# A change to a kernel

A Trainium2 kernel in Tile. Each change is traced through the code before it is run; then its result is given, and at the end why.

## The inputs

From the reference program:

~~~python
D_MODEL = 2048
BATCH = 1
SEQ = 1024
DEPTH = 1
DEC_BATCH = 1
DEC_SEQ = 512
PAST_LEN = 128
MIX_WIDTH = D_MODEL
HEAD_DIM = 128
ATTN_WIDTH = MIX_WIDTH // 2
N_HEADS = ATTN_WIDTH // HEAD_DIM
N_KV = 2
GROUP = N_HEADS // N_KV
KV_WIDTH = N_KV * HEAD_DIM
WINDOW = 128
BLOCK = 128
ROPE_THETA = 10000.0
GMLP_WIDTH = MIX_WIDTH - ATTN_WIDTH
GMLP_HEAD_DIM = 128
N_GMLP_HEADS = GMLP_WIDTH // GMLP_HEAD_DIM
CHUNK = 128
PLE_DIM = 256
EPS = 1e-6
IN_SPLITS = (
    ATTN_WIDTH,
    ATTN_WIDTH + KV_WIDTH,
    ATTN_WIDTH + 2 * KV_WIDTH,
    2 * ATTN_WIDTH + 2 * KV_WIDTH,
    2 * ATTN_WIDTH + 2 * KV_WIDTH + GMLP_WIDTH,
    2 * ATTN_WIDTH + 2 * KV_WIDTH + 2 * GMLP_WIDTH,
)
IN_WIDTH = 2 * ATTN_WIDTH + 2 * KV_WIDTH + 3 * GMLP_WIDTH
kernel_name = "hymba_window_gqa_gmlp_sandwich_ple_encoder"
_drawn_inputs = setup_inputs
def setup_inputs(seed: int = 0) -> dict:
    key = jax.random.key(seed)
    ks = jax.random.split(key, 16)
    f = jnp.float32
    nrm = jax.random.normal
    return {
        "x_prompt": nrm(ks[0], (BATCH, SEQ, D_MODEL), f),
        "x_sample": nrm(ks[1], (DEC_BATCH, DEC_SEQ, D_MODEL), f),
        "p_prompt": nrm(ks[2], (DEPTH, BATCH, SEQ, PLE_DIM), f),
        "p_sample": nrm(ks[3], (DEPTH, DEC_BATCH, DEC_SEQ, PLE_DIM), f),
        "pre_norm_g": 1.0 + 0.05 * nrm(ks[4], (DEPTH, D_MODEL), f),
        "w_in": nrm(ks[5], (DEPTH, D_MODEL, IN_WIDTH), f) * D_MODEL ** -0.5,
        "attn_sink": 0.5 * nrm(ks[6], (DEPTH, N_HEADS), f),
        "gmlp_ln_g": 1.0 + 0.05 * nrm(ks[7], (DEPTH, GMLP_WIDTH), f),
        "gmlp_ln_b": 0.02 * nrm(ks[8], (DEPTH, GMLP_WIDTH), f),
        "gmlp_ws": nrm(ks[9], (DEPTH, N_GMLP_HEADS, CHUNK, CHUNK), f) * CHUNK ** -0.5,
        "gmlp_bs": 1.0 + 0.05 * nrm(ks[10], (DEPTH, N_GMLP_HEADS, CHUNK), f),
        "w_out": nrm(ks[11], (DEPTH, MIX_WIDTH, D_MODEL), f) * MIX_WIDTH ** -0.5,
        "post_norm_g": 1.0 + 0.05 * nrm(ks[12], (DEPTH, D_MODEL), f),
        "w_pe": nrm(ks[13], (DEPTH, PLE_DIM, D_MODEL), f) * PLE_DIM ** -0.5,
        "w_pg": nrm(ks[14], (DEPTH, D_MODEL, D_MODEL), f) * D_MODEL ** -0.5,
    }
def setup_inputs(seed=0):
    import zlib
    import numpy as np
    out = dict(_drawn_inputs(seed))
    spreads = {}
    factors = {'attn_sink': 8.0, 'gmlp_ln_b': 6.411}
    for name, (base, spread) in spreads.items():
        noise = np.random.default_rng([zlib.crc32(name.encode()), seed]).standard_normal(out[name].shape)
        drawn = base * np.exp(spread * noise) if base else spread * noise
        out[name] = __import__('jax').numpy.asarray(drawn.astype(out[name].dtype))
    for name, factor in factors.items():
        out[name] = (out[name] * factor).astype(out[name].dtype)
    return out
~~~

## The kernel

This version passes the check below. Lines that stand in the diff are not repeated here, as marked.

~~~python
# ... lines 1 to 3 stand in the diff
from concourse import mybir
from concourse.masks import make_identity
from concourse._compat import with_exitstack
F32 = mybir.dt.float32
F32R = mybir.dt.float32r
AF = mybir.ActivationFunctionType
ALU = mybir.AluOpType
P = 128
D = 2048
KT = D // P
T = 512
NQ = T // P
# ... lines 16 to 37 stand in the diff
        return psum.tile([P, T], F32, tag="ps", name=name)
    ident = const.tile([P, P], F32, tag="ident", name="ident")
    make_identity(nc, ident)
    ones = const.tile([P, P], F32, tag="ones", name="ones")
    nc.vector.memset(ones, 1.0)
    nhalf = const.tile([P, NQ], F32, tag="nhalf", name="nhalf")
    nc.vector.memset(nhalf, -0.5)
    pre_sb = const.tile([P, KT], F32, tag="pre", name="pre_sb")
    nc.sync.dma_start(out=pre_sb, in_=pre_g)
    late = {}
    def load_late():
        for name, src, shape in (("post", post_g, [P, KT]), ("sink", sink, [P, NH]),
                                 ("mask", mask, [P, 3 * P]), ("ws", wsT, [P, NH * P]),
                                 ("bs", bs, [P, NH * P])):
            t = const.tile(shape, F32, tag=name, name=f"{name}_sb")
            s = src if name not in ("sink", "bs") else src.partition_broadcast(P)
            nc.sync.dma_start(out=t, in_=s)
            late[name] = t
# ... lines 56 to 327 stand in the diff
                t = work(f"{nm}{r}_{hf}")
                nc.sync.dma_start(out=t, in_=src[:, hf * T:(hf + 1) * T].partition_broadcast(P))
# ... lines 330 to 432 stand in the diff
def _columns(w):
    n = w.shape[1] // P
    return w.reshape(KT, P, n, P).transpose(2, 1, 0, 3).reshape(n, P, KT * P)
def _groups(w):
    n = w.shape[1] // T
    return w.reshape(4, 4, P, n, T).transpose(3, 0, 2, 1, 4).reshape(4 * n, P, 4 * T)
def kernel(**inputs):
    import numpy as np
    import concourse.bacc as _bacc
    from concourse.bass_utils import run_bass_kernel_spmd as _run
    a = {k: np.asarray(v) for k, v in inputs.items()}
    xT = np.ascontiguousarray(np.concatenate([a["x_prompt"][0], a["x_sample"][0]], 0).T)
    pT = np.ascontiguousarray(np.concatenate([a["p_prompt"][0, 0], a["p_sample"][0, 0]], 0).T)
# ... lines 446 to 457 stand in the diff
    wall = np.ascontiguousarray(np.concatenate(parts, 0))
    e = np.arange(0, P, 2, dtype=np.float32) / np.float32(P)
    inv = (np.float32(1.0) / (10000.0 ** e.astype(np.float64)).astype(np.float32)).astype(np.float32)
    ang = (np.arange(1024, dtype=np.float32)[None, :] * inv[:, None]).astype(np.float64)
    c, s = np.cos(ang).astype(np.float32), np.sin(ang).astype(np.float32)
    cos = np.ascontiguousarray(np.concatenate([c, c], 0))
    sin = np.ascontiguousarray(np.concatenate([s, -s], 0))
    d = np.arange(P)[:, None] + P - np.arange(3 * P)[None, :]
    mask = np.where(np.abs(d) <= P, 0.0, -1e30).astype(np.float32)
    cn = np.ascontiguousarray
    arrays = {
        "xT": xT, "pT": pT, "wall": wall,
        "pre_g": cn(a["pre_norm_g"][0].reshape(KT, P).T),
        "post_g": cn(a["post_norm_g"][0].reshape(KT, P).T),
        "sink": cn(a["attn_sink"][0].reshape(1, NH)),
        "ln_g": cn(a["gmlp_ln_g"][0].reshape(1, 1024)),
        "ln_b": cn(a["gmlp_ln_b"][0].reshape(1, 1024)),
        "wsT": cn(a["gmlp_ws"][0].transpose(2, 0, 1).reshape(P, NH * P)),
        "bs": cn(a["gmlp_bs"][0].reshape(1, NH * P)),
        "cos": cos, "sin": sin, "mask": mask,
    }
    nc = _bacc.Bacc("TRN2", target_bir_lowering=False, num_devices=1)
    args = [nc.dram_tensor(n, v.shape, F32, kind="ExternalInput").ap() for n, v in arrays.items()]
    args.append(nc.dram_tensor("outT", (D, 3 * T), F32, kind="ExternalOutput").ap())
    with tile.TileContext(nc, schedule_with_timeline_sim=True) as tc:
        tile_encoder_layer(tc, *args)
    r = _run(nc, [arrays], core_ids=[0])
    o = np.asarray(r.results[0]["outT"]).T
    return cn(o[0:1024])[None], cn(o[1024:1536])[None]
~~~

## The check

Each version is built for the chip and then run in the instruction-level simulator with its race detector on. The run must end, and the outputs must be finite and agree with the reference within bounds. A version can fail by a data race, a semaphore race, a deadlock, NaN or inf, wrong values, a read of memory that it has not written, or a refusal by the build. The simulator fills memory that was never written with NaN and refuses most reads of bytes that still belong to an earlier tile. Tile gives a tile its slot at its first write; tiles of one tag take their slots in the order in which the code first writes them, while other ready work may be reordered; a deadlock over slots is found when the kernel is built.

## Change 1, to the kernel above

~~~diff
--- before.py
+++ after.py
@@ -1,3 +1,4 @@
+import heapq
 from contextlib import ExitStack
 import concourse.bass as bass
 import concourse.tile as tile
@@ -16,22 +17,52 @@
 NH = 8
 EPS = 1e-6
 SCALE = float(P) ** -0.5
-NSLOT = 52
+NQUAD = 13
 W_CHUNKS = 78
+class Line:
+    def __init__(self):
+        self.now = 0.0
+        self.jobs = []
+        self.count = 0
+    def spawn(self, gen, after=0.0):
+        self.count += 1
+        job = [gen, False]
+        heapq.heappush(self.jobs, (self.now + after, self.count, job))
+        return job
+    def _step(self):
+        due, c, job = heapq.heappop(self.jobs)
+        self.now = max(self.now, due)
+        try:
+            wait = next(job[0])
+            heapq.heappush(self.jobs, (self.now + wait, c, job))
+        except StopIteration:
+            job[1] = True
+    def spend(self, us):
+        self.now += us
+    def run_due(self):
+        while self.jobs and self.jobs[0][0] <= self.now:
+            self._step()
+    def finish(self, job):
+        while not job[1]:
+            self._step()
 @with_exitstack
 def tile_encoder_layer(ctx: ExitStack, tc: tile.TileContext, xT, pT, wall, pre_g, post_g, sink,
                        ln_g, ln_b, wsT, bs, cos, sin, mask, out):
     nc = tc.nc
     const = ctx.enter_context(tc.tile_pool(name="const", bufs=1))
-    rawp = ctx.enter_context(tc.tile_pool(name="rawp", bufs=2))
+    rawp = ctx.enter_context(tc.tile_pool(name="rawp", bufs=3))
     wp = ctx.enter_context(tc.tile_pool(name="wp", bufs=3))
-    slots = ctx.enter_context(tc.tile_pool(name="slots", bufs=NSLOT))
-    wk = ctx.enter_context(tc.tile_pool(name="wk", bufs=6))
-    att = ctx.enter_context(tc.tile_pool(name="att", bufs=3))
-    small = ctx.enter_context(tc.tile_pool(name="small", bufs=3))
+    quads = ctx.enter_context(tc.tile_pool(name="quads", bufs=NQUAD))
+    wk = ctx.enter_context(tc.tile_pool(name="wk", bufs=5))
+    att = ctx.enter_context(tc.tile_pool(name="att", bufs=2))
+    small = ctx.enter_context(tc.tile_pool(name="small", bufs=2))
     psum = ctx.enter_context(tc.tile_pool(name="psum", bufs=8, space=bass.MemoryType.PSUM))
-    def slot(name, dt=F32):
-        return slots.tile([P, T], dt, tag="slot", name=name)
+    ctx.enter_context(tc.manual_schedule(engines={mybir.EngineType.PE}))
+    line = Line()
+    def quad(name, dt=F32):
+        return quads.tile([P, 4, T], dt, tag="quad", name=name)
+    def pair(name):
+        return quad(f"{name}h", F32R), quad(f"{name}l", F32R)
     def work(name, dt=F32):
         return wk.tile([P, T], dt, tag="wk", name=name)
     def bank(name):
@@ -56,272 +87,329 @@
         t = const.tile([P, NH], F32, tag="nsink", name="nsink_sb")
         nc.vector.tensor_scalar(out=t, in0=late["sink"], scalar1=-1.0, scalar2=None, op0=ALU.mult)
         late["nsink"] = t
-    kT = {p: const.tile([P, 2, 640], F32R, tag=f"kT{p}", name=f"kT_{p}") for p in ("hi", "lo")}
-    v_sb = const.tile([P, 5, 256], F32, tag="v", name="v_sb")
+    kT = [const.tile([P, 2, 640], F32R, tag=f"kT{p}", name=f"kT_{p}") for p in "hl"]
+    v_sb = [const.tile([P, 5, 256], F32R, tag=f"v{p}", name=f"v_{p}") for p in "hl"]
     class Stream:
         def __init__(self):
             self.i = 0
             self.ready = []
-        def pull(self):
-            if self.i >= 3 * W_CHUNKS:
+            self.raws = []
+            self.total = 3 * W_CHUNKS * 2
+            self.loaded = 0
+        def load(self):
+            if self.loaded < self.total:
+                i = self.loaded
+                raw = rawp.tile([P, 1024], F32, tag="raw", name=f"raw{i}")
+                c, h = (i // 2) % W_CHUNKS, i % 2
+                nc.sync.dma_start(out=raw, in_=wall[c, :, h * 1024:(h + 1) * 1024])
+                self.raws.append(raw)
+                self.loaded += 1
+        def split(self):
+            if self.i >= self.total:
                 return
-            raw = rawp.tile([P, 2048], F32, tag="raw", name=f"raw{self.i}")
-            nc.sync.dma_start(out=raw, in_=wall[self.i % W_CHUNKS])
-            halves = []
-            for h in range(2):
-                s = raw[:, h * 1024:(h + 1) * 1024]
-                hi = wp.tile([P, 1024], F32R, tag="whi", name=f"whi{self.i}_{h}")
-                lo = wp.tile([P, 1024], F32R, tag="wlo", name=f"wlo{self.i}_{h}")
-                nc.scalar.activation(hi, s, AF.Copy)
-                nc.vector.tensor_tensor(out=lo, in0=s, in1=hi.bitcast(F32), op=ALU.subtract)
-                halves.append((hi, lo))
-            self.ready.append(halves)
+            if not self.raws:
+                self.load()
+            raw = self.raws.pop(0)
+            hi = wp.tile([P, 1024], F32R, tag="whi", name=f"whi{self.i}")
+            lo = wp.tile([P, 1024], F32R, tag="wlo", name=f"wlo{self.i}")
+            nc.scalar.activation(hi, raw, AF.Copy)
+            nc.vector.tensor_tensor(out=lo, in0=raw, in1=hi.bitcast(F32), op=ALU.subtract)
+            self.ready.append((hi, lo))
             self.i += 1
+            while len(self.raws) < 2 and self.loaded < self.total:
+                self.load()
         def next(self):
-            while len(self.ready) < 2 and self.i < 3 * W_CHUNKS:
-                self.pull()
+            while len(self.ready) < 2 and self.i < self.total:
+                self.split()
             return self.ready.pop(0)
     stream = Stream()
-    def mm3(ps, l, r, start, stop, **kw):
+    def mm3(ps, l, r, start, stop, us, **kw):
         nc.tensor.matmul(ps, lhsT=l[0], rhs=r[0], start=start, stop=False, **kw)
         nc.tensor.matmul(ps, lhsT=l[0], rhs=r[1], start=False, stop=False, **kw)
         nc.tensor.matmul(ps, lhsT=l[1], rhs=r[0], start=False, stop=stop, **kw)
-    def cut(pair, a, b):
-        return pair[0][:, a:b], pair[1][:, a:b]
-    def split(src, name, alloc=slot):
-        hi, lo = alloc(f"{name}h", F32R), alloc(f"{name}l", F32R)
-        nc.scalar.activation(hi, src, AF.Copy)
-        nc.vector.tensor_tensor(out=lo, in0=src, in1=hi.bitcast(F32), op=ALU.subtract)
-        return hi, lo
+        line.spend(3 * us)
+    def cut(pr, a, b):
+        return pr[0][:, a:b], pr[1][:, a:b]
+    def tile_of(prs, k):
+        pr = prs[k // 4]
+        return pr[0][:, k % 4, :], pr[1][:, k % 4, :]
+    def split_to(src, dst):
+        nc.scalar.activation(dst[0], src, AF.Copy)
+        nc.vector.tensor_tensor(out=dst[1], in0=src, in1=dst[0].bitcast(F32), op=ALU.subtract)
     def column(acts, name):
-        w = stream.next()
         ps = bank(f"ps_{name}")
         for k in range(KT):
+            if k % 8 == 0:
+                w = stream.next()
             a = (k % 8) * P
-            mm3(ps, cut(w[k // 8], a, a + P), acts[k], k == 0, k == KT - 1)
+            mm3(ps, cut(w, a, a + P), tile_of(acts, k), k == 0, k == KT - 1, 0.213)
+            line.run_due()
         return ps
-    def group(acts, name):
+    def group(acts, name, need=None):
         pss = [bank(f"ps_{name}{c}") for c in range(4)]
-        for ch in range(4):
-            w = stream.next()
-            for k in range(ch * 4, ch * 4 + 4):
-                for c in range(4):
-                    a = (k % 2) * 512 + c * P
-                    mm3(pss[c], cut(w[(k % 4) // 2], a, a + P), acts[k], k == 0, k == KT - 1)
+        for k in range(KT):
+            if k % 2 == 0:
+                w = stream.next()
+            if need is not None:
+                need(k)
+            for c in range(4):
+                a = (k % 2) * 512 + c * P
+                mm3(pss[c], cut(w, a, a + P), tile_of(acts, k), k == 0, k == KT - 1, 0.213)
+            line.run_due()
         return pss
     def rstd_of(acc, name, n=NQ):
         ps = bank(f"ps_ss_{name}")
         for t in range(n):
             nc.tensor.matmul(ps[:, t:t + 1], lhsT=acc[:, t * P:(t + 1) * P], rhs=ones[:, 0:1],
                              start=True, stop=True)
-        col = small.tile([P, NQ], F32, tag="rstd", name=f"rstd_{name}")
+        col = small.tile([P, NQ], F32, tag=f"rstd{n}", name=f"rstd_{name}")
         nc.vector.tensor_scalar(out=col[:, 0:n], in0=ps[:, 0:n], scalar1=1.0 / D, scalar2=EPS,
                                 op0=ALU.mult, op1=ALU.add)
         nc.gpsimd.tensor_tensor(out=col[:, 0:n], in0=col[:, 0:n], in1=nhalf[:, 0:n], op=ALU.pow)
         return col
-    def over_partitions(col, name, alloc):
+    def diag_of(col, name):
         dg = work(f"dg_{name}")
         nc.vector.tensor_tensor(out=dg.rearrange("p (t q) -> p t q", t=NQ),
                                 in0=ident.unsqueeze(1).broadcast_to([P, NQ, P]),
                                 in1=col.unsqueeze(2).broadcast_to([P, NQ, P]), op=ALU.mult)
+        return dg
+    def over_partitions(dg, name, b):
         ps = bank(f"ps_b_{name}")
         nc.tensor.matmul(ps, lhsT=ones, rhs=dg, start=True, stop=True)
-        b = alloc(f"rb_{name}")
+        line.spend(0.85)
         nc.scalar.activation(b, ps, AF.Copy)
-        return b
-    rB = {}
-    rcol = {}
-    acc_pool = ctx.enter_context(tc.tile_pool(name="accp", bufs=1))
-    def accum(acc, k, sq, eng):
-        if k == 0:
+    def accum(acc, first, sq, eng):
+        if first:
             eng.tensor_copy(out=acc, in_=sq)
         else:
             eng.tensor_tensor(out=acc, in0=acc, in1=sq, op=ALU.add)
-    def prep_h(r, todo, k0, k1):
-        if k0 == 0:
-            todo["h"] = []
-            todo["acc"] = acc_pool.tile([P, T], F32, tag="acc", name=f"accx{r}")
+    def prep_h(r, st, k0, k1):
         for k in range(k0, k1):
+            if k == 0:
+                st["h"] = []
+                st["acc"] = wk.tile([P, T], F32, tag="acc", name=f"accx{r}", bufs=1)
+            if k % 4 == 0:
+                st["h"].append(pair(f"h{r}_{k // 4}"))
             x = work(f"x{r}_{k}")
             nc.sync.dma_start(out=x, in_=xT[k * P:(k + 1) * P, r * T:(r + 1) * T])
-            hi, lo = slot(f"h{r}_{k}h", F32R), slot(f"h{r}_{k}l", F32R)
+            hi, lo = tile_of(st["h"], k)
             nc.scalar.activation(hi, x, AF.Copy, scale=pre_sb[:, k:k + 1])
             nc.vector.scalar_tensor_tensor(out=lo, in0=x, scalar=pre_sb[:, k:k + 1],
                                            in1=hi.bitcast(F32), op0=ALU.mult, op1=ALU.subtract)
-            todo["h"].append((hi, lo))
-            sq = work(f"sqx{r}_{k}")
-            nc.scalar.activation(sq, x, AF.Square)
-            accum(todo["acc"], k, sq, nc.gpsimd)
-    def prep_extra():
-        hx = []
-        acc = acc_pool.tile([P, P], F32, tag="accx", name="acc_ex", bufs=1)
-        for j in range(4):
-            x = work(f"xe{j}")
-            xv = x.rearrange("p (k t) -> p k t", k=4)
-            nc.sync.dma_start(out=xv, in_=xT[j * 512:(j + 1) * 512, T:T + P]
-                              .rearrange("(k p) t -> p k t", p=P))
-            hi, lo = slot(f"hx{j}h", F32R), slot(f"hx{j}l", F32R)
-            sq = work(f"sqe{j}")
-            nc.scalar.activation(sq, x, AF.Square)
-            for i in range(4):
-                k, s = 4 * j + i, slice(i * P, (i + 1) * P)
-                nc.scalar.activation(hi[:, s], x[:, s], AF.Copy, scale=pre_sb[:, k:k + 1])
-                nc.vector.scalar_tensor_tensor(out=lo[:, s], in0=x[:, s], scalar=pre_sb[:, k:k + 1],
-                                               in1=hi[:, s].bitcast(F32), op0=ALU.mult, op1=ALU.subtract)
-                hx.append((hi[:, s], lo[:, s]))
-                accum(acc, k, sq[:, s], nc.gpsimd)
-        return hx, acc
-    def rope(src, c, s, dsts, name, n):
+            nc.scalar.activation(x, x, AF.Square)
+            accum(st["acc"], k == 0, x, nc.gpsimd)
+    def prep_extra(st, j):
+        if j == 0:
+            st["hx"] = pair("hx")
+            st["accx"] = wk.tile([P, P], F32, tag="accx", name="acc_ex", bufs=1)
+        x = work(f"xe{j}")
+        nc.sync.dma_start(out=x.rearrange("p (k t) -> p k t", k=4),
+                          in_=xT[j * 512:(j + 1) * 512, T:T + P].rearrange("(k p) t -> p k t", p=P))
+        hi, lo = st["hx"][0][:, j, :], st["hx"][1][:, j, :]
+        for i in range(4):
+            k, s = 4 * j + i, slice(i * P, (i + 1) * P)
+            nc.scalar.activation(hi[:, s], x[:, s], AF.Copy, scale=pre_sb[:, k:k + 1])
+            nc.vector.scalar_tensor_tensor(out=lo[:, s], in0=x[:, s], scalar=pre_sb[:, k:k + 1],
+                                           in1=hi[:, s].bitcast(F32), op0=ALU.mult, op1=ALU.subtract)
+        nc.scalar.activation(x, x, AF.Square)
+        for i in range(4):
+            accum(st["accx"], 4 * j + i == 0, x[:, i * P:(i + 1) * P], nc.gpsimd)
+    def rope(src, c, s, dst, name, n):
         a, b = work(f"ra_{name}"), work(f"rb_{name}")
         nc.vector.tensor_tensor(out=a[:, 0:n], in0=src, in1=c, op=ALU.mult)
         nc.vector.tensor_tensor(out=b[0:64, 0:n], in0=src[64:128], in1=s[64:128], op=ALU.mult)
         nc.vector.tensor_tensor(out=b[64:128, 0:n], in0=src[0:64], in1=s[0:64], op=ALU.mult)
-        nc.gpsimd.tensor_tensor(out=a[:, 0:n], in0=a[:, 0:n], in1=b[:, 0:n], op=ALU.add)
-        hi, lo = dsts
-        nc.scalar.activation(hi, a[:, 0:n], AF.Copy)
-        nc.vector.tensor_tensor(out=lo, in0=a[:, 0:n], in1=hi.bitcast(F32), op=ALU.subtract)
-    def block(r, cur, nxt):
+        nc.vector.tensor_tensor(out=a[:, 0:n], in0=a[:, 0:n], in1=b[:, 0:n], op=ALU.add)
+        split_to(a[:, 0:n], dst)
+    def block(r, st, nxt):
         if r == 0:
-            prep_h(0, cur, 0, 1)
-            stream.pull()
-            prep_h(0, cur, 1, KT)
-            hx, acc_ex = prep_extra()
+            for j in range(4):
+                prep_h(0, st, 4 * j, 4 * j + 1)
+                prep_extra(st, j)
+                prep_h(0, st, 4 * j + 1, 4 * j + 4)
         elif r == 1:
-            for p in ("hi", "lo"):
+            for p in range(2):
                 nc.vector.tensor_copy(out=kT[p][:, :, 0:256], in_=kT[p][:, :, 384:640].bitcast(F32))
-            nc.gpsimd.tensor_copy(out=v_sb[:, 0:2, :], in_=v_sb[:, 3:5, :])
-        acts = cur["h"]
+                nc.gpsimd.tensor_copy(out=v_sb[p][:, 0:2, :], in_=v_sb[p][:, 3:5, :].bitcast(F32))
+        h = st["h"]
         t0 = 1 if r == 1 else 0
         nk = T - t0 * P
         ps_k = [bank(f"ps_k{r}_{i}") for i in range(2)]
         ps_v = [bank(f"ps_v{r}_{i}") for i in range(2)]
         ps_x = bank("ps_x") if r == 0 else None
-        for ch in range(4):
-            w = stream.next()
-            for k in range(4 * ch, 4 * ch + 4):
-                a = (k % 2) * 512
-                wt = w[(k % 4) // 2]
-                for i in range(2):
-                    mm3(ps_k[i][:, 0:nk], cut(wt, a + i * P, a + (i + 1) * P),
-                        cut(acts[k], t0 * P, T), k == 0, k == KT - 1)
-                for t in range(t0, NQ):
-                    mm3(ps_v[t // 2][:, (t % 2) * 256:(t % 2) * 256 + 256],
-                        cut(acts[k], t * P, (t + 1) * P), cut(wt, a + 256, a + 512),
-                        k == 0 and (t % 2 == 0 or t == t0), k == KT - 1, skip_group_check=True)
-                if r == 0:
-                    mm3(ps_x, hx[k], cut(wt, a, a + 512), k == 0, k == KT - 1)
+        for k in range(KT):
+            if k % 2 == 0:
+                w = stream.next()
+            a = (k % 2) * 512
+            act = tile_of(h, k)
+            for i in range(2):
+                mm3(ps_k[i][:, 0:nk], cut(w, a + i * P, a + (i + 1) * P), cut(act, t0 * P, T),
+                    k == 0, k == KT - 1, nk / 2400.)
+            for t in range(t0, NQ):
+                mm3(ps_v[t // 2][:, (t % 2) * 256:(t % 2) * 256 + 256],
+                    cut(act, t * P, (t + 1) * P), cut(w, a + 256, a + 512),
+                    k == 0 and (t % 2 == 0 or t == t0), k == KT - 1, 0.109, skip_group_check=True)
+            if r == 0:
+                hx = st["hx"]
+                s = slice((k % 4) * P, (k % 4 + 1) * P)
+                mm3(ps_x, [hx[p][:, k // 4, s] for p in range(2)], cut(w, a, a + 512),
+                    k == 0, k == KT - 1, 0.213)
+            line.run_due()
         if r == 0:
             load_late()
-        rc = rstd_of(cur["acc"], f"pre{r}")
-        rb = over_partitions(rc, f"pre{r}", lambda n: wk.tile([P, T], F32, tag="rb", name=n, bufs=1))
-        pos = T if r == 1 else 0
-        cs = []
-        for nm, src in (("cos", cos), ("sin", sin)):
-            t = wk.tile([P, T], F32, tag=nm, name=f"{nm}{r}", bufs=1)
-            nc.sync.dma_start(out=t, in_=src[:, pos:pos + T])
-            nc.vector.tensor_tensor(out=t, in0=t, in1=rb, op=ALU.mult)
-            cs.append(t)
+        rb = wk.tile([P, T], F32, tag="rb", name=f"rb{r}", bufs=1)
+        cs = [wk.tile([P, T], F32, tag=nm, name=f"{nm}{r}", bufs=1) for nm in ("cos", "sin")]
+        shared = {}
         k0 = 256 if r == 1 else 0
-        for i in range(2):
-            rope(ps_k[i][:, 0:nk], cs[0][:, t0 * P:T], cs[1][:, t0 * P:T],
-                 [kT[p][:, i, k0:k0 + nk] for p in ("hi", "lo")], f"k{r}_{i}", nk)
-        for t in range(t0, NQ):
-            nc.scalar.activation(v_sb[:, t + (1 if r == 1 else 0), :],
-                                 ps_v[t // 2][:, (t % 2) * 256:(t % 2) * 256 + 256], AF.Copy,
-                                 scale=rc[:, t:t + 1])
-        if r == 0:
-            rx = rstd_of(acc_ex, "ex", 1)
-            nc.scalar.activation(v_sb[:, 4, :], ps_x[:, 256:512], AF.Copy, scale=rx[:, 0:1])
-            kx = work("kx")
-            nc.scalar.activation(kx[:, 0:256], ps_x[:, 0:256], AF.Copy, scale=rx[:, 0:1])
-            ps_t = bank("ps_kxt")
+        def finish_kv():
+            yield 3.0
+            rc = shared["rc"] = rstd_of(st["acc"], f"pre{r}")
+            dg = diag_of(rc, f"pre{r}")
+            vs = [(t, t + (1 if r == 1 else 0), ps_v[t // 2][:, (t % 2) * 256:(t % 2) * 256 + 256],
+                   rc[:, t:t + 1]) for t in range(t0, NQ)]
+            if r == 0:
+                rx = rstd_of(st["accx"], "ex", 1)
+                vs.append((4, 4, ps_x[:, 256:512], rx[:, 0:1]))
+            for t, b, src, sc in vs:
+                v = work(f"v{r}_{t}")
+                nc.scalar.activation(v[:, 0:256], src, AF.Copy, scale=sc)
+                split_to(v[:, 0:256], [x[:, b, :] for x in v_sb])
+            yield 4.0
+            over_partitions(dg, f"pre{r}", rb)
+            pos = T if r == 1 else 0
+            for t, src in zip(cs, (cos, sin)):
+                nc.sync.dma_start(out=t, in_=src[:, pos:pos + T])
+                nc.vector.tensor_tensor(out=t, in0=t, in1=rb, op=ALU.mult)
             for i in range(2):
-                nc.tensor.transpose(ps_t[:, i * P:(i + 1) * P], kx[:, i * P:(i + 1) * P], ident)
-            ct = work("cos_ex")
-            nc.sync.dma_start(out=ct[:, 0:P], in_=cos[:, T:T + P])
-            nc.sync.dma_start(out=ct[:, P:2 * P], in_=sin[:, T:T + P])
-            for i in range(2):
-                rope(ps_t[:, i * P:(i + 1) * P], ct[:, 0:P], ct[:, P:2 * P],
-                     [kT[p][:, i, 512:640] for p in ("hi", "lo")], f"kx{i}", P)
-        mix = [None] * KT
+                rope(ps_k[i][:, 0:nk], cs[0][:, t0 * P:T], cs[1][:, t0 * P:T],
+                     [x[:, i, k0:k0 + nk] for x in kT], f"k{r}_{i}", nk)
+            if r == 0:
+                kx = work("kx")
+                nc.scalar.activation(kx[:, 0:256], ps_x[:, 0:256], AF.Copy, scale=rx[:, 0:1])
+                yield 3.0
+                ps_t = bank("ps_kxt")
+                for i in range(2):
+                    nc.tensor.transpose(ps_t[:, i * P:(i + 1) * P], kx[:, i * P:(i + 1) * P], ident)
+                ct = work("cos_ex")
+                nc.sync.dma_start(out=ct[:, 0:P], in_=cos[:, T:T + P])
+                nc.sync.dma_start(out=ct[:, P:2 * P], in_=sin[:, T:T + P])
+                for i in range(2):
+                    rope(ps_t[:, i * P:(i + 1) * P], ct[:, 0:P], ct[:, P:2 * P],
+                         [x[:, i, 512:640] for x in kT], f"kx{i}", P)
+        kv_job = line.spawn(finish_kv())
+        mix = [None] * 4
         qb0 = 1 if r == 1 else 0
         nkb = 4 if r == 2 else 5
-        def attend(i, q, sga):
-            g = i // 4
-            nm = small.tile([P, NQ], F32, tag="nm", name=f"nm{r}_{i}")
-            sm = small.tile([P, NQ], F32, tag="sm", name=f"sm{r}_{i}")
-            es = small.tile([P, NQ], F32, tag="es", name=f"es{r}_{i}")
-            ps_, spans = [], []
-            for n in range(NQ):
-                b0, b1 = max(0, qb0 + n - 1), min(nkb, qb0 + n + 2)
-                m0 = (b0 - (qb0 + n - 1)) * P
-                w = (b1 - b0) * P
-                s = bank(f"ps_s{r}_{i}_{n}")
-                mm3(s[:, 0:w], cut(q, n * P, (n + 1) * P),
-                    [kT[p][:, g, b0 * P:b1 * P] for p in ("hi", "lo")], True, True)
-                p = att.tile([P, 384], F32, tag="p", name=f"p{r}_{i}_{n}", bufs=5)
+        def attend(g, n, q):
+            nm = small.tile([P, 4], F32, tag="nm", name=f"nm{r}_{g}_{n}")
+            sm = small.tile([P, 4], F32, tag="sm", name=f"sm{r}_{g}_{n}")
+            es = small.tile([P, 4], F32, tag="es", name=f"es{r}_{g}_{n}")
+            b0, b1 = max(0, qb0 + n - 1), min(nkb, qb0 + n + 2)
+            m0 = (b0 - (qb0 + n - 1)) * P
+            w = (b1 - b0) * P
+            ps_ = []
+            for i in range(4):
+                hd = 4 * g + i
+                s = bank(f"ps_s{r}_{hd}_{n}")
+                mm3(s[:, 0:w], [x[:, i, n * P:(n + 1) * P] for x in q],
+                    [x[:, g, b0 * P:b1 * P] for x in kT], True, True, w / 2400.)
+                p = att.tile([P, 384], F32, tag="p", name=f"p{r}_{hd}_{n}", bufs=6)
                 nc.vector.tensor_tensor_reduce(out=p[:, 0:w], in0=s[:, 0:w],
                                                in1=late["mask"][:, m0:m0 + w], op0=ALU.add, op1=ALU.min,
-                                               scale=-SCALE, scalar=late["nsink"][:, i:i + 1],
-                                               accum_out=nm[:, n:n + 1])
-                nc.scalar.activation(p[:, 0:w], p[:, 0:w], AF.Exp, scale=-1.0, bias=nm[:, n:n + 1],
-                                     accum_out=sm[:, n:n + 1])
+                                               scale=-SCALE, scalar=late["nsink"][:, hd:hd + 1],
+                                               accum_out=nm[:, i:i + 1])
+                nc.scalar.activation(p[:, 0:w], p[:, 0:w], AF.Exp, scale=-1.0, bias=nm[:, i:i + 1],
+                                     accum_out=sm[:, i:i + 1])
                 ps_.append(p)
-                spans.append((b0, b1))
-            nc.scalar.activation(es, nm, AF.Exp, bias=late["sink"][:, i:i + 1])
+                yield 1.5
+            nc.vector.tensor_tensor(out=es, in0=nm, in1=late["sink"][:, 4 * g:4 * g + 4], op=ALU.add)
+            nc.scalar.activation(es, es, AF.Exp)
             nc.vector.tensor_tensor(out=sm, in0=sm, in1=es, op=ALU.add)
             nc.vector.reciprocal(out=sm, in_=sm)
-            o = bank(f"ps_o{r}_{i}")
+            for i in range(4):
+                nc.vector.tensor_scalar(out=ps_[i][:, 0:w], in0=ps_[i][:, 0:w],
+                                        scalar1=sm[:, i:i + 1], scalar2=None, op0=ALU.mult)
+            yield 5.0
+            pts = []
+            for b in range(b1 - b0):
+                tp = bank(f"ps_t{r}_{g}_{n}_{b}")
+                for i in range(4):
+                    nc.tensor.transpose(tp[:, i * P:(i + 1) * P], ps_[i][:, b * P:(b + 1) * P], ident)
+                line.spend(0.43)
+                pt = [att.tile([P, T], F32R, tag=f"pt{x}", name=f"pt{x}{r}_{g}_{n}_{b}") for x in "hl"]
+                split_to(tp, pt)
+                pts.append(pt)
+                if b < b1 - b0 - 1:
+                    yield 1.0
+            yield 3.0
+            o = bank(f"ps_o{r}_{g}_{n}")
+            for b in range(b0, b1):
+                mm3(o, [x[:, b, g * P:(g + 1) * P] for x in v_sb], pts[b - b0], b == b0, b == b1 - 1, 0.213)
+            a = mix[g][:, :, n * P:(n + 1) * P]
+            nc.vector.tensor_tensor(out=a, in0=o.rearrange("p (i q) -> p i q", i=4), in1=a, op=ALU.mult)
+        jobs = []
+        for g in range(2):
+            sga = mix[g] = quad(f"mixa{r}_{g}")
+            for i in range(4):
+                ps = column(h, f"ga{r}_{4 * g + i}")
+                if g == 0 and i == 0:
+                    line.finish(kv_job)
+                nc.vector.tensor_tensor(out=sga[:, i, :], in0=ps, in1=rb, op=ALU.mult)
+            nc.scalar.activation(sga, sga, AF.Silu)
+            q = pair(f"q{r}_{g}")
+            for i in range(4):
+                ps = column(h, f"q{r}_{4 * g + i}")
+                rope(ps, cs[0], cs[1], [x[:, i, :] for x in q], f"q{r}_{4 * g + i}", T)
             for n in range(NQ):
-                b0, b1 = spans[n]
-                w = (b1 - b0) * P
-                p = ps_[n]
-                nc.vector.tensor_scalar(out=p[:, 0:w], in0=p[:, 0:w], scalar1=sm[:, n:n + 1],
-                                        scalar2=None, op0=ALU.mult)
-                tp = bank(f"ps_t{r}_{i}_{n}")
-                for b in range(b1 - b0):
-                    nc.tensor.transpose(tp[:, b * P:(b + 1) * P], p[:, b * P:(b + 1) * P], ident)
-                pt = att.tile([P, 384], F32, tag="pt", name=f"pt{r}_{i}_{n}")
-                nc.scalar.activation(pt[:, 0:w], tp[:, 0:w], AF.Copy)
-                for b in range(b0, b1):
-                    nc.tensor.matmul(o[:, n * P:(n + 1) * P], lhsT=v_sb[:, b, g * P:(g + 1) * P],
-                                     rhs=pt[:, (b - b0) * P:(b - b0 + 1) * P],
-                                     start=b == b0, stop=b == b1 - 1)
-            nc.vector.tensor_tensor(out=sga, in0=o, in1=sga, op=ALU.mult)
-            mix[i] = sga
-        def gate(ps, name, fn):
-            t = work(f"{name}_t")
-            nc.vector.tensor_tensor(out=t, in0=ps, in1=rb, op=ALU.mult)
-            return t
-        for j in range(NH // 2):
-            gts = []
-            for i in (2 * j, 2 * j + 1):
-                ps = column(acts, f"ga{r}_{i}")
-                t = gate(ps, f"ga{r}_{i}", AF.Silu)
-                gts.append(t)
-            sg = []
-            for i, t in zip((2 * j, 2 * j + 1), gts):
-                s = slot(f"sga{r}_{i}")
-                nc.scalar.activation(s, t, AF.Silu)
-                sg.append(s)
-            for i in (2 * j, 2 * j + 1):
-                ps = column(acts, f"q{r}_{i}")
-                q = [slot(f"q{p}{r}_{i}", F32R) for p in "hl"]
-                rope(ps, cs[0], cs[1], q, f"q{r}_{i}", T)
-                attend(i, q, sg[i - 2 * j])
-        vn = [[None, None] for _ in range(NQ)]
+                jobs.append(line.spawn(attend(g, n, q), 7.0 + 9.0 * n))
+        def up(hf):
+            gu = mix[2 + hf] = quad(f"gu{r}_{hf}")
+            for i in range(4):
+                ps = column(h, f"u{r}_{4 * hf + i}")
+                nc.vector.tensor_tensor(out=gu[:, i, :], in0=ps, in1=rb, op=ALU.mult)
+            nc.scalar.activation(gu, gu, AF.Gelu)
+        def gate(hf):
+            for i in range(4):
+                ps = column(h, f"gg{r}_{4 * hf + i}")
+                t = work(f"gg{r}_{4 * hf + i}")
+                nc.vector.tensor_tensor(out=t, in0=ps, in1=rb, op=ALU.mult)
+                nc.scalar.activation(t, t, AF.Silu)
+                g = mix[2 + hf][:, i, :]
+                nc.gpsimd.tensor_tensor(out=g, in0=g, in1=t, op=ALU.mult)
+        vn = [None, None]
+        def mixing(hf):
+            for i in range(4):
+                hd = 4 * hf + i
+                pm = bank(f"ps_m{r}_{hd}")
+                for t in range(NQ):
+                    nc.tensor.matmul(pm[:, t * P:(t + 1) * P], lhsT=vn[hf][:, t, i * P:(i + 1) * P],
+                                     rhs=late["ws"][:, hd * P:(hd + 1) * P], start=True, stop=True)
+                    line.spend(0.214)
+                m = work(f"m{r}_{hd}")
+                nc.vector.tensor_tensor(out=m.rearrange("p (t q) -> p t q", t=NQ),
+                                        in0=pm.rearrange("p (t q) -> p t q", t=NQ),
+                                        in1=late["bs"][:, hd * P:(hd + 1) * P].unsqueeze(1)
+                                        .broadcast_to([P, NQ, P]), op=ALU.add)
+                g = mix[2 + hf][:, i, :]
+                nc.gpsimd.tensor_tensor(out=g, in0=g, in1=m, op=ALU.mult)
+                yield 2.0
+        up(0)
         for hf in range(2):
             pss = [bank(f"ps_vg{r}_{hf}_{t}") for t in range(NQ)]
-            for ch in range(4):
-                w = stream.next()
-                for k in range(4 * ch, 4 * ch + 4):
-                    a = (k % 2) * 512
-                    for t in range(NQ):
-                        mm3(pss[t], cut(acts[k], t * P, (t + 1) * P),
-                            cut(w[(k % 4) // 2], a, a + 512), k == 0, k == KT - 1)
+            for k in range(KT):
+                if k % 2 == 0:
+                    w = stream.next()
+                a = (k % 2) * 512
+                for t in range(NQ):
+                    mm3(pss[t], cut(tile_of(h, k), t * P, (t + 1) * P), cut(w, a, a + 512),
+                        k == 0, k == KT - 1, 0.213)
+                line.run_due()
+            if hf == 0:
+                for j in jobs:
+                    line.finish(j)
+            vn[hf] = quad(f"vn{r}_{hf}")
             for t in range(NQ):
-                vn[t][hf] = slot(f"vn{r}_{t}_{hf}")
-                nc.scalar.activation(vn[t][hf], pss[t], AF.Gelu, scale=rc[:, t:t + 1])
+                nc.scalar.activation(vn[hf][:, t, :], pss[t], AF.Gelu, scale=shared["rc"][:, t:t + 1])
         lnw = []
         for nm, src in (("lng", ln_g), ("lnb", ln_b)):
             for hf in range(2):
@@ -330,103 +418,96 @@
                 lnw.append(t)
         mv = small.tile([P, NQ, 2], F32, tag="mv", name=f"mv{r}")
         for t in range(NQ):
-            st = small.tile([P, 2, 6], F32, tag="st", name=f"st{r}_{t}")
+            sb = small.tile([P, 2, 6], F32, tag="st", name=f"st{r}_{t}")
             for hf in range(2):
-                nc.vector.bn_stats(out=st[:, hf, :], in_=vn[t][hf])
-            nc.vector.bn_aggr(out=mv[:, t, :], in_=st)
+                nc.vector.bn_stats(out=sb[:, hf, :], in_=vn[hf][:, t, :])
+            nc.vector.bn_aggr(out=mv[:, t, :], in_=sb)
         rv = small.tile([P, NQ], F32, tag="rv", name=f"rv{r}")
         nc.vector.tensor_scalar(out=rv, in0=mv[:, :, 1], scalar1=EPS, scalar2=None, op0=ALU.add)
         nc.gpsimd.tensor_tensor(out=rv, in0=rv, in1=nhalf, op=ALU.pow)
         for hf in range(2):
             for t in range(NQ):
-                z = vn[t][hf]
+                z = vn[hf][:, t, :]
                 nc.vector.tensor_scalar(out=z, in0=z, scalar1=mv[:, t, 0:1], scalar2=rv[:, t:t + 1],
                                         op0=ALU.subtract, op1=ALU.mult)
                 nc.gpsimd.tensor_tensor(out=z, in0=z, in1=lnw[hf], op=ALU.mult)
                 nc.vector.tensor_tensor(out=z, in0=z, in1=lnw[2 + hf], op=ALU.add)
-        for hf in range(2):
-            gu = []
-            for i in range(4 * hf, 4 * hf + 4):
-                ps = column(acts, f"u{r}_{i}")
-                t = slot(f"gu{r}_{i}")
-                nc.vector.tensor_tensor(out=t, in0=ps, in1=rb, op=ALU.mult)
-                gu.append(t)
-            for t in gu:
-                nc.scalar.activation(t, t, AF.Gelu)
-            for i in range(4 * hf, 4 * hf + 4):
-                pm = bank(f"ps_m{r}_{i}")
-                for t in range(NQ):
-                    nc.tensor.matmul(pm[:, t * P:(t + 1) * P],
-                                     lhsT=vn[t][hf][:, (i % 4) * P:(i % 4 + 1) * P],
-                                     rhs=late["ws"][:, i * P:(i + 1) * P], start=True, stop=True)
-                m = work(f"m{r}_{i}")
-                nc.vector.tensor_tensor(out=m.rearrange("p (t q) -> p t q", t=NQ),
-                                        in0=pm.rearrange("p (t q) -> p t q", t=NQ),
-                                        in1=late["bs"][:, i * P:(i + 1) * P].unsqueeze(1)
-                                        .broadcast_to([P, NQ, P]), op=ALU.add)
-                g = gu[i % 4]
-                nc.gpsimd.tensor_tensor(out=g, in0=g, in1=m, op=ALU.mult)
-            for i in range(4 * hf, 4 * hf + 4):
-                ps = column(acts, f"gg{r}_{i}")
-                t = work(f"gg{r}_{i}")
-                nc.vector.tensor_tensor(out=t, in0=ps, in1=rb, op=ALU.mult)
-                nc.scalar.activation(t, t, AF.Silu)
-                nc.vector.tensor_tensor(out=gu[i % 4], in0=gu[i % 4], in1=t, op=ALU.mult)
-                mix[NH + i] = gu[i % 4]
-        mx = [split(mix[k], f"mx{r}_{k}") for k in range(KT)]
+        mj = line.spawn(mixing(0), 24.0)
+        gate(0)
+        line.finish(mj)
+        up(1)
+        mj = line.spawn(mixing(1), 5.0)
+        gate(1)
+        line.finish(mj)
+        mx = []
+        for j in range(4):
+            pr = pair(f"mx{r}_{j}")
+            for i in range(4):
+                split_to(mix[j][:, i, :], [x[:, i, :] for x in pr])
+            mx.append(pr)
         ys = []
-        accy = acc_pool.tile([P, T], F32, tag="acc", name=f"accy{r}")
+        accy = wk.tile([P, T], F32, tag="acc", name=f"accy{r}", bufs=1)
         def leave_y(ps, k):
-            y = slot(f"y{r}_{k}")
-            nc.scalar.activation(y, ps, AF.Copy, scale=late["post"][:, k:k + 1])
+            if k % 4 == 0:
+                ys.append(quad(f"y{r}_{k // 4}"))
+            nc.scalar.activation(ys[k // 4][:, k % 4, :], ps, AF.Copy, scale=late["post"][:, k:k + 1])
             sq = work(f"sqy{r}_{k}")
             nc.scalar.activation(sq, ps, AF.Square)
-            accum(accy, k, sq, nc.gpsimd)
-            ys.append(y)
+            accum(accy, k == 0, sq, nc.vector if k > 12 else nc.gpsimd)
         for k, ps in enumerate(group(mx, f"y{r}_")):
             leave_y(ps, k)
         for k in range(4, KT):
             leave_y(column(mx, f"y{r}_{k}"), k)
-        pp = []
+        pq = quad(f"pp{r}", F32R)
         for k in range(2):
             t = work(f"p{r}_{k}")
             nc.sync.dma_start(out=t, in_=pT[k * P:(k + 1) * P, r * T:(r + 1) * T])
-            pp.append(split(t, f"pp{r}_{k}"))
+            split_to(t, [pq[:, k, :], pq[:, 2 + k, :]])
+        ryb = wk.tile([P, T], F32, tag="rb", name=f"ryb{r}", bufs=1)
+        x2 = []
+        def norm_y():
+            yield 3.0
+            dg = diag_of(rstd_of(accy, f"post{r}"), f"post{r}")
+            yield 4.0
+            over_partitions(dg, f"post{r}", ryb)
+            for k in range(KT):
+                if k % 4 == 0:
+                    x2.append(pair(f"x2{r}_{k // 4}"))
+                x = work(f"xr{r}_{k}")
+                nc.sync.dma_start(out=x, in_=xT[k * P:(k + 1) * P, r * T:(r + 1) * T])
+                y = ys[k // 4][:, k % 4, :]
+                nc.gpsimd.tensor_tensor(out=y, in0=y, in1=ryb, op=ALU.mult)
+                nc.vector.tensor_tensor(out=x, in0=x, in1=y, op=ALU.add)
+                split_to(x, tile_of(x2, k))
+        nj = line.spawn(norm_y())
         pe = []
-        for c in range(2):
-            w = stream.next()
-            for j in range(8):
-                ps = bank(f"ps_pe{r}_{8 * c + j}")
-                for k in range(2):
-                    a = (j % 4) * 256 + k * P
-                    mm3(ps, cut(w[j // 4], a, a + P), pp[k], k == 0, k == 1)
-                t = slot(f"pe{r}_{8 * c + j}")
-                nc.scalar.activation(t, ps, AF.Copy)
-                pe.append(t)
-        ry = rstd_of(accy, f"post{r}")
-        ryb = over_partitions(ry, f"post{r}", work)
-        x2 = []
-        for k in range(KT):
-            x = work(f"xr{r}_{k}")
-            nc.sync.dma_start(out=x, in_=xT[k * P:(k + 1) * P, r * T:(r + 1) * T])
-            nc.gpsimd.tensor_tensor(out=ys[k], in0=ys[k], in1=ryb, op=ALU.mult)
-            nc.vector.tensor_tensor(out=x, in0=x, in1=ys[k], op=ALU.add)
-            x2.append(split(x, f"x2{r}_{k}"))
+        for j in range(16):
+            if j % 4 == 0:
+                w = stream.next()
+                pe.append(quad(f"pe{r}_{j // 4}"))
+            ps = bank(f"ps_pe{r}_{j}")
+            for k in range(2):
+                a = (j % 4) * 256 + k * P
+                mm3(ps, cut(w, a, a + P), [pq[:, k, :], pq[:, 2 + k, :]], k == 0, k == 1, 0.213)
+            line.run_due()
+            nc.scalar.activation(pe[-1][:, j % 4, :], ps, AF.Copy)
+        line.finish(nj)
         def leave(ps, k):
             s = work(f"sg{r}_{k}")
             nc.scalar.activation(s, ps, AF.Sigmoid)
-            nc.vector.tensor_tensor(out=s, in0=s, in1=pe[k], op=ALU.mult)
-            nc.gpsimd.tensor_tensor(out=s, in0=s, in1=x2[k][1].bitcast(F32), op=ALU.add)
-            nc.vector.tensor_tensor(out=s, in0=s, in1=x2[k][0].bitcast(F32), op=ALU.add)
+            nc.vector.tensor_tensor(out=s, in0=s, in1=pe[k // 4][:, k % 4, :], op=ALU.mult)
+            hi, lo = tile_of(x2, k)
+            nc.gpsimd.tensor_tensor(out=s, in0=s, in1=lo.bitcast(F32), op=ALU.add)
+            nc.vector.tensor_tensor(out=s, in0=s, in1=hi.bitcast(F32), op=ALU.add)
             nc.sync.dma_start(out=out[k * P:(k + 1) * P, r * T:(r + 1) * T], in_=s)
         for k, ps in enumerate(group(x2, f"pg{r}_")):
             leave(ps, k)
         for k in range(4, KT):
             leave(column(x2, f"pg{r}_{k}"), k)
-            if nxt is not None and k - 4 < 10:
+            if nxt is not None and k < 12:
                 prep_h(r + 1, nxt, k - 4, k - 3)
         if nxt is not None:
-            prep_h(r + 1, nxt, 10, KT)
+            prep_h(r + 1, nxt, 8, KT)
     state = [{}, {}, {}]
     for r in range(3):
         block(r, state[r], state[r + 1] if r < 2 else None)
@@ -446,12 +527,8 @@
     w_in, w_out, w_pe, w_pg = a["w_in"][0], a["w_out"][0], a["w_pe"][0], a["w_pg"][0]
     q, ga = _columns(w_in[:, 0:1024]), _columns(w_in[:, 1536:2560])
     u, gg = _columns(w_in[:, 2560:3584]), _columns(w_in[:, 4608:5632])
-    parts = [_groups(w_in[:, 1024:1536])]
-    for j in range(4):
-        parts += [ga[2 * j:2 * j + 2], q[2 * j:2 * j + 2]]
-    parts.append(_groups(w_in[:, 3584:4608]))
-    for j in range(2):
-        parts += [u[4 * j:4 * j + 4], gg[4 * j:4 * j + 4]]
+    parts = [_groups(w_in[:, 1024:1536]), ga[0:4], q[0:4], ga[4:8], q[4:8], u[0:4],
+             _groups(w_in[:, 3584:4608]), gg[0:4], u[4:8], gg[4:8]]
     parts += [_groups(w_out[:, 0:512]), _columns(w_out[:, 512:])]
     parts.append(w_pe.reshape(2, P, 2, 8, P).transpose(2, 1, 3, 0, 4).reshape(2, P, 2048))
     parts += [_groups(w_pg[:, 0:512]), _columns(w_pg[:, 512:])]
~~~

### Trace

**Step 1. Hunks.**
- Hunk 1 adds `import heapq`.
- Hunk 2 adds `Line`, a build-time clock that steps generators. `slots` (52 × 2 KiB) becomes `quads` (13 × 8 KiB); `rawp`, `wk`, `att`, `small` depths change; PE order becomes manual.
- Hunk 3 splits `v_sb` into hi/lo F32R, streams half chunks, turns K/V finishing, attention, mixing and `norm_y` into jobs, and makes attention run per (group, query block) with four heads.
- Hunk 4 re-indexes the layer norm, re-tiles `mx`, `ys`, `pe`, `x2`, and moves prefetch to `k < 12`.
- Hunk 5 reorders `wall`.

**Step 2. Does it fit?** Bytes per partition:
- quads: 13 × 8192 = 106496.
- wk: 5 × 2048 + 2048 (acc) + 512 (accx) + 3 × 2048 = 18944.
- rawp: 12288. wp: 6 × 4096 = 24576.
- att: 6 × 1536 + 4 × 2048 = 17408.
- const: 512 + 512 + 1536 + 4096 + 4096 + kT 10240 + v 10240 + about 208 = 31440.
- small: about 176 × 2 = 352.

The sum is 211504. The Trainium skill's SBUF page gives 224 KiB less 16 KiB of descriptor scratch, about 208 KiB. About 1.5 KiB remains. Rounding tiny tiles to 32 bytes keeps it inside; rounding them to 128 bytes would add about 2.1 KiB and overflow. Nothing printed settles the rounding, so a residual risk stays.

**Step 3. Does the weight order match?** Consumption: K/V 4 chunks, ga0–3, q0–3, ga4–7, q4–7, u0–3, two value groups (8), gg0–3, u4–7, gg4–7. `parts` now reads the same. With w_out 16, pe 2 and pg 16, the total is 78. `column` takes two halves, `group` eight (`k % 2 == 0`), and pe one half per four `j` with `a = (j % 4) * 256 + k * P`, which is the old layout halved. `next()` keeps current, next and previous halves: three, equal to `wp` bufs.

**Step 4. Do 13 quads suffice?**
- r=0 start: h 8, hx 2 = 10; mixa0 11; q0 pair 13.
- mixa1 takes an hx slot, whose readers ended in the K/V loop: 12.
- q1h makes 13; q1l needs q0 back. The q0 readers are the score matmuls of jobs n = 0..3, due at 7, 16, 25, 34 µs. Job 3's four end near 43. The first q1 write follows five columns of 10.2 µs, beyond 51. They precede it in PE order.
- gu0: 8 + 2 + 2 + 1 = 13. vn0 and vn1 replace q1 after `line.finish(j)`: 13.
- gu1 needs vn0 back, and `line.finish(mj)` stands before `up(1)`.
- mx: mix 4 + 8 = 12. ys reuse mix slots: 12; pq 13.

**Step 5. The tail of a block.** ys 4 + pq 1 leave 8 free. Order: pe0, pe1, then about seven microseconds in, `norm_y` writes all of x2. x2_0 to x2_2 use the last six. x2_3 needs two, and y0 to y2 have been consumed by then. pe2 takes the third, pe3 takes y3's. Live: 1 + 4 + 8 = 13. `norm_y`'s only PE work precedes those stalls, so nothing waits backwards.

Prefetch: x2 8 + pe 4, with pq free. At k=4, h0 takes pq's and pe0's slots, pe0 having been read by `leave(0..3)`. At k=8, h1h takes pe1's; h1l waits for `leave(11)`. Meanwhile x4, x5, x6 sit in `work` awaiting their lo write, leaving two of five slots for s9, s10, s11 to cycle. s11 comes before x7 in tag order, so `leave(11)` completes and frees pe2. The chain opens. h2 and h3 come after the last column.

**Step 6. Attention slots.** `p` has 6, a job holds 4. With steps of 0.64 µs, job n scores at 0, 2.4, 4.8, 7.2, normalises near 9.6, transposes at 14.7, 16.4, 18.1, and multiplies near 21.7. Job n+1 starts at 9 and its third and fourth scores lack a `p` until job n's last transposes. Job n+2's first score at 18 may also wait. That is three held banks, plus one or two for columns, leaving at least three for `tp` and `o`. PE does not stop before those transposes.

Could this meet the four held banks of the value group? Job 3 of g=1 starts at 34 and its product comes near 56; `up(0)` lasts 41 µs plus about 14–20 µs of job time. At most the tail of the last job falls there, when no score is waiting for `p`.

**Step 7. `pt` has two slots and a job makes three.** The third pair waits for pts[0]. Its reader is `mm3(o, ..., pts[b - b0], b == b0, ...)`, whose first trip needs only pts[0]. PE runs that trip, the slot returns, ACT writes pts[2], the third trip follows. `tp2` holds one bank meanwhile. No cycle.

**Step 8. PSUM in K/V finishing.** ps_k 2, ps_v 2, ps_x 1, column ga0 1: six. The statistic banks use the other two and are drained by DVE without need of ga0. Only then is ga0's evacuation, which needs `rb`, traced, after `line.finish(kv_job)`. So `rb` has its writer first, and `shared["rc"]` is set before use.

**Step 9. `work` with 5.** The layer norm holds four (`lng`, `lnb`); its z loop asks for none, so gate tiles use the fifth, then returned ones. `finish_kv` holds `dg` while v tiles rotate through four. Closed.

**Step 10. Values.** `es` is exp(nm + sink) with columns 4g..4g+3, as before. `tp` holds keys × (head, query); `o` is head-dim × (head, query), matching `o.rearrange("p (i q) -> p i q", i=4)` and `mix[g][:, :, n*P:(n+1)*P]`. v block 4 is the extra block; at r=1 blocks 3, 4 move to 0, 1 and new ones land at t + 1. Tile `4j + i` matches w_out rows. Gate and mix products commute.

**Step 11. Operands and banks.** F32R operands are written as F32R by ACT or DVE splits, or by copies of already split values. GpSimd touches only SBUF. In `split_to(tp, pt)` ACT and DVE both read a bank, but the DVE subtract reads `dst[0]`, so it follows ACT. That matters because the Trainium skill's PSUM page makes simultaneous reads of a bank quadrant a collision. Interleaved accumulation groups each own a whole bank, so no `first_mm` clears another's bits. `small` tags with two slots: nm of job n+2 waits on job n's normalisation, already traced.

**Step 12. Forecast.** No certain fault appears. The riskiest new access is the third `pt`, closed by the first trip of the `o` loop; next are h1l in prefetch and the 1.5 KiB of space. A build failure over space or slots is the likeliest alternative. A pass is expected.

Verdict before the run: it passes the check (chance of passing: 77 in 100).

### Result

The version passed the check.

## Why change 1 passed

A near version read memory that it had not written, or went out of bounds:

~~~text
RuntimeError: Attempt to read data for sbuf tensor gu0_1_3500 (id: 437) accessed memory that's potentially conflicting with
  - vn0_0_2902 (line 63, id: 369)
~~~

From that version to this one:

~~~diff
--- before.py
+++ after.py
@@ -436,8 +436,8 @@
         gate(0)
         line.finish(mj)
-        mj = line.spawn(mixing(1), 12.0)
         up(1)
+        mj = line.spawn(mixing(1), 5.0)
+        gate(1)
         line.finish(mj)
-        gate(1)
         mx = []
         for j in range(4):
~~~

The place is the in-place product in `mixing(1)`: `g = mix[2 + hf][:, i, :]`, multiplied by `m` on Pool. It reads the quad that `up(1)` fills one quarter per column and passes through Gelu only at the end. Here `mj = line.spawn(mixing(1), 5.0)` follows `up(1)`, so all four quarters are written and Gelu is applied before the first read is traced; `line.finish(mj)` precedes `mx`.

The near version spawned the job before `up(1)`, with delay 12.0. A column costs 48 × 0.213 ≈ 10.2 µs and `run_due` runs inside it, so the job starts in the second column, with only quarter 0 written and no Gelu yet. Its next step, 2.0 µs later plus about 0.86 µs of matmuls, still lies in that column: quarter 1 of `gu0_1` is unwritten. The message names `gu0_1` against `vn0_0`, the quad whose slot it reused; quarter 1 is the likely read, since no index is printed. The rule comes from the check and message: bytes never written still belong to the earlier tile. A quarter read before Gelu would also give wrong values (not run).

On a chip. No chip run of this version is shown, and a pass in the simulator leaves that open.

The trace in hindsight. The forecast was right, but no step asked whether `mixing(1)` runs after `up(1)` has written its quad. Step 4 closes only slot reuse for this pair: "`line.finish(mj)` stands before `up(1)`". Step 10's "Gate and mix products commute" leaves the Gelu order unchecked.

False in step 11: "Interleaved accumulation groups each own a whole bank". `ps_v[t // 2]` holds two groups per bank; they are safe because `start` is `k == 0 and (t % 2 == 0 or t == t0)` and the columns are disjoint.

Step 2's sum recounts to 211504 bytes. The pass settles its rounding doubt and, for the build, the slot chains of steps 4 to 7. Step 6's times are estimates. Step 5's "about seven microseconds in" is short: the waits of 3.0 and 4.0 are tested only at `run_due`, every 6 × 0.213 ≈ 1.28 µs, so `norm_y` writes x2 in the trip `j = 7`, about 10.2 µs in; `pe1` is still the last quad opened, so its slot count stands. Step 1 places `norm_y` in hunk 3, but the diff has it in hunk 4.

To carry over. When work is moved into a job stepped inside another loop, check by clock and by trace order that each sub-tile the job updates in place has been written, and has had every operation that does not commute with the job's product (here Gelu), before the job's step that reads it.
